# A change to a kernel

A Trainium2 kernel in Tile. Each change is traced through the code before it is run; then its result is given, and at the end why.

## The inputs

From the reference program:

~~~python
D_MODEL = 1024
BATCH = 1
SEQ = 1024
DEPTH = 1
DEC_BATCH = 1
DEC_SEQ = 32
PAST_LEN = 512
CHUNK = 64
N_PREV_CHUNKS = 8
BAND_PAST = N_PREV_CHUNKS * CHUNK
BAND = BAND_PAST + CHUNK
HEAD_DIM = 64
D_MIX = D_MODEL
D_A = D_MIX // 2
D_B = D_MIX - D_A
N_HEADS_A = D_A // HEAD_DIM
N_HEADS_B = D_B // HEAD_DIM
REL_CLIP = 128
SB_BLOCK = 128
D_PLE = 256
RMS_EPS = 1e-6
D_IN = 4 * D_A + 4 * D_B
ATTN_SCALE = HEAD_DIM ** -0.5
NEG_INF = -1e30
SPLIT_IDX = [int(v) for v in np.cumsum([D_A] * 4 + [D_B] * 4)[:-1]]
kernel_name = "hybrid_band_stickbreaking_stream_step"
_drawn_inputs = setup_inputs
def setup_inputs(seed: int = 0) -> dict:
    key = jax.random.key(seed)
    ks = jax.random.split(key, 16)
    f32 = jnp.float32
    la = min(BAND_PAST, PAST_LEN)
    nrm = lambda k, shape: jax.random.normal(k, shape, f32)
    return {
        "x_prompt": nrm(ks[0], (BATCH, SEQ, D_MODEL)),
        "x_sample": nrm(ks[1], (DEC_BATCH, DEC_SEQ, D_MODEL)),
        "p_prompt": nrm(ks[2], (DEPTH, BATCH, SEQ, D_PLE)),
        "p_sample": nrm(ks[3], (DEPTH, DEC_BATCH, DEC_SEQ, D_PLE)),
        "cache_a_k": nrm(ks[4], (DEPTH, DEC_BATCH, la, N_HEADS_A, HEAD_DIM)),
        "cache_a_v": nrm(ks[5], (DEPTH, DEC_BATCH, la, N_HEADS_A, HEAD_DIM)),
        "cache_b_k": nrm(ks[6], (DEPTH, DEC_BATCH, PAST_LEN, N_HEADS_B, HEAD_DIM)),
        "cache_b_v": nrm(ks[7], (DEPTH, DEC_BATCH, PAST_LEN, N_HEADS_B, HEAD_DIM)),
        "g_pre": 1.0 + 0.05 * nrm(ks[8], (DEPTH, D_MODEL)),
        "w_in": nrm(ks[9], (DEPTH, D_MODEL, D_IN)) * D_MODEL ** -0.5,
        "rel_bias": 0.1 * nrm(ks[10], (DEPTH, N_HEADS_A, 2 * REL_CLIP + 1)),
        "w_out": nrm(ks[11], (DEPTH, D_MIX, D_MODEL)) * D_MIX ** -0.5,
        "g_post": 1.0 + 0.05 * nrm(ks[12], (DEPTH, D_MODEL)),
        "w_ple": nrm(ks[13], (DEPTH, D_PLE, D_MODEL)) * D_PLE ** -0.5,
        "w_ple_gate": nrm(ks[14], (DEPTH, D_MODEL, D_MODEL)) * D_MODEL ** -0.5,
    }
def setup_inputs(seed=0):
    import zlib
    import numpy as np
    out = dict(_drawn_inputs(seed))
    spreads = {}
    factors = {'rel_bias': 6.319}
    for name, (base, spread) in spreads.items():
        noise = np.random.default_rng([zlib.crc32(name.encode()), seed]).standard_normal(out[name].shape)
        drawn = base * np.exp(spread * noise) if base else spread * noise
        out[name] = __import__('jax').numpy.asarray(drawn.astype(out[name].dtype))
    for name, factor in factors.items():
        out[name] = (out[name] * factor).astype(out[name].dtype)
    return out
~~~

## The kernel

This version passes the check below.

~~~python
from contextlib import ExitStack
import concourse.bass as bass
import concourse.tile as tile
from concourse import mybir
from concourse.masks import make_identity
from concourse._compat import with_exitstack
F32 = mybir.dt.float32
F32R = mybir.dt.float32r
AF = mybir.ActivationFunctionType
ALU = mybir.AluOpType
P = 128
D = 1024
SEQ = 1024
NS = 32
T = SEQ + NS
CH = 352
NCH = 3
KD = 8
PAST = 512
HD = 64
NEG = -1e30
EPS = 1e-6
SCALE = HD ** -0.5
NT = 9
def f(ap):
    return ap.bitcast(F32)
@with_exitstack
def stream_step(
    ctx: ExitStack, tc: tile.TileContext,
    x_prompt, x_sample, p_prompt, p_sample,
    cache_a_k, cache_a_v, cache_b_k, cache_b_v,
    g_pre, w_in, rel_bias, w_out, g_post, w_ple, w_gate,
    y_p, y_s, ak_p, av_p, bk_p, bv_p, ak_s, av_s, bk_s, bv_s,
):
    nc = tc.nc
    dma = nc.sync.dma_start
    const = ctx.enter_context(tc.tile_pool(name="const", bufs=1))
    dram = ctx.enter_context(tc.tile_pool(name="scratch", bufs=1, space=bass.MemoryType.DRAM))
    ps = ctx.enter_context(tc.tile_pool(name="ps", bufs=1, space=bass.MemoryType.PSUM))
    PS_BUFS = {"mm": 2, "S": 3, "T": 2, "PV": 1}
    def psum(tag, name):
        return ps.tile([P, 512], F32, tag=tag, name=name, bufs=PS_BUFS[tag])
    o_dr = [dram.tile([8, P, 2 * P], F32, tag=f"o_dr{g}", name=f"o_dr{g}") for g in range(4)]
    os_dr = dram.tile([8, P, NS], F32, tag="os_dr", name="os_dr")
    g_dr = dram.tile([8, P, T], F32, tag="g_dr", name="g_dr")
    r_dr = dram.tile([8, 768], F32, tag="r_dr", name="r_dr")
    ple_dr = dram.tile([T, D], F32, tag="ple_dr", name="ple_dr")
    small = ctx.enter_context(tc.tile_pool(name="small", bufs=1))
    wpool = ctx.enter_context(tc.tile_pool(name="wpool", bufs=1, side="right"))
    top = ExitStack()
    hnp = top.enter_context(tc.tile_pool(name="hnp", bufs=1, side="right"))
    hnh = [hnp.tile([P, KD, CH], F32R, tag=f"hnh{c}", name=f"hnh{c}") for c in range(NCH)]
    hnl = [hnp.tile([P, KD, CH], F32R, tag=f"hnl{c}", name=f"hnl{c}") for c in range(NCH)]
    at2 = top.enter_context(tc.tile_pool(name="at2", bufs=1, side="right"))
    at_stack = ExitStack()
    ident = const.tile([P, P], F32, tag="ident", name="ident")
    make_identity(nc, ident)
    halfp = const.tile([P, 1], F32, tag="halfp", name="halfp")
    nc.gpsimd.memset(halfp, -0.5)
    maskb = const.tile([P, P], F32, tag="maskb", name="maskb")
    nc.gpsimd.memset(maskb, 0.0)
    nc.gpsimd.affine_select(
        out=maskb, in_=maskb, pattern=[[-1, P]], base=0, channel_multiplier=1,
        compare_op=ALU.is_gt, fill=NEG,
    )
    masks = const.tile([P, NS], F32, tag="masks", name="masks")
    qsS = const.tile([P, 4, NS], F32, tag="qsS", name="qsS")
    ksS = const.tile([P, 4, NS], F32, tag="ksS", name="ksS")
    vsT = const.tile([NS, 4, P], F32, tag="vsT", name="vsT")
    at0 = ctx.enter_context(tc.tile_pool(name="at0", bufs=1))
    at = at_stack.enter_context(tc.tile_pool(name="at", bufs=1))
    opnd = [at0, at]
    def rstd_of(ms, name, n):
        r = small.tile([P, 1], F32, tag="rstd", name=name, bufs=4)
        nc.gpsimd.tensor_scalar(r[0:n], ms[0:n], EPS, None, ALU.add)
        nc.gpsimd.tensor_tensor(r[0:n], r[0:n], halfp[0:n], ALU.pow)
        return r
    NAMES = ["qA", "kA", "vA", "gA", "qB", "kB", "vB", "gB"]
    raws, loaded = {}, {}
    def load_w(j):
        if j >= len(order) or j in raws:
            return
        kind, p = order[j]
        c0 = NAMES.index(kind) * 512 + p * P
        raws[j] = []
        for kh in range(2):
            raw = wpool.tile([P, 4, P], F32, tag="wr", name=f"wr_{kind}{p}_{kh}", bufs=4)
            dma(raw, w_in[0, kh * 512:(kh + 1) * 512, c0:c0 + P].rearrange("(k p) c -> p k c", p=P))
            raws[j].append(raw)
    def ensure(j):
        if j >= len(order) or j in loaded:
            return
        load_w(j)
        kind, p = order[j]
        loaded[j] = []
        for kh in range(2):
            raw = raws[j][kh]
            hi = wpool.tile([P, 4, P], F32R, tag="wh", name=f"wh_{kind}{p}_{kh}", bufs=4)
            lo = wpool.tile([P, 4, P], F32R, tag="wl", name=f"wl_{kind}{p}_{kh}", bufs=4)
            nc.vector.tensor_copy(hi, raw)
            nc.gpsimd.tensor_tensor(lo, raw, f(hi), ALU.subtract)
            loaded[j].append((hi, lo))
    def load_x(t):
        n = min(P, T - t * P)
        xt = at.tile([P, D], F32, tag="om", name=f"x{t}", bufs=3)
        dma(xt[0:n], x_prompt[0, t * P:t * P + n, :] if t < 8 else x_sample[0])
        return xt, n
    HALF = [slice(0, 512), slice(512, 1024)]
    TURN = {(1, 0): "S", (1, 1): "S", (2, 0): "S", (2, 1): "PV"}
    def norm_tile(t, xt, n, gp):
        sq = at.tile([P, D], F32, tag="be", name=f"sq{t}", bufs=3)
        ms = small.tile([P, 1], F32, tag="ms", name=f"ms{t}", bufs=4)
        nc.scalar.activation(sq[0:n], xt[0:n], AF.Square, scale=1.0 / 32.0, accum_out=ms[0:n])
        r = rstd_of(ms, f"rs{t}", n)
        for kh in range(2):
            nc.vector.scalar_tensor_tensor(sq[0:n, HALF[kh]], xt[0:n, HALF[kh]], r[0:n], gp[0:n, HALF[kh]], ALU.mult, ALU.mult)
            pt = psum(TURN.get((t, kh), "T"), f"ptx{t}_{kh}")
            for k in range(4):
                nc.tensor.transpose(pt[:, k * P:k * P + n], sq[0:n, (kh * 4 + k) * P:(kh * 4 + k + 1) * P], ident[0:n, 0:n])
            src = pt.rearrange("p (k t) -> p k t", k=4)
            lo_t, end = t * P, t * P + n
            a = lo_t
            while a < end:
                c = a // CH
                b = min(end, (c + 1) * CH)
                dst = (slice(None), slice(kh * 4, kh * 4 + 4), slice(a - c * CH, b - c * CH))
                sv = src[:, :, a - lo_t:b - lo_t]
                nc.scalar.copy(hnh[c][dst], sv)
                nc.vector.tensor_tensor(hnl[c][dst], sv, f(hnh[c][dst]), ALU.subtract)
                a = b
    def bias_rows():
        rb = at.tile([8, 257], F32, tag="om", name="rb", bufs=3)
        dma(rb, rel_bias[0])
        R = at.tile([8, 768], F32, tag="be", name="R", bufs=3)
        nc.gpsimd.memset(R, 0.0)
        nc.vector.tensor_scalar(R[:, 256:768], R[:, 256:768], rb[:, 0:1], None, ALU.add)
        nc.vector.tensor_copy(R[:, 0:256], rb[:, 0:256][:, ::-1])
        dma(r_dr, R)
    def bias_src(h, rows, first, cols):
        base = r_dr[h:h + 1, 640 - first - cols:641 - first]
        return bass.AP(tensor=base.tensor, offset=base.offset, ap=[[1, rows], [1, cols]])
    KDh, KLD, Lq, V2 = {}, {}, {}, {}
    def halves(h):
        return slice(h * HD, (h + 1) * HD), slice((1 - h) * HD, (2 - h) * HD)
    def prep_k(nm, h, st):
        r, o = halves(h)
        kd = opnd[h].tile([P, SEQ], F32R, tag=f"kd{h}", name=f"kd{nm}{h}")
        kl = opnd[h].tile([P, SEQ], F32R, tag=f"kl{h}", name=f"kl{nm}{h}")
        nc.vector.tensor_copy(kd[r], st[r, 0:SEQ])
        nc.vector.tensor_tensor(kl[r], st[r, 0:SEQ], f(kd[r]), ALU.subtract)
        dma(f(kd[o]), f(kd[r]))
        dma(f(kl[o]), f(kl[r]))
        KDh[h], KLD[h] = kd, kl
    def prep_q(nm, h, st):
        r, o = halves(h)
        L = opnd[h].tile([P, SEQ], F32R, tag=f"L{h}", name=f"L{nm}{h}")
        nc.vector.tensor_copy(L[r], st[r, 0:SEQ])
        nc.vector.tensor_tensor(L[o], st[r, 0:SEQ], f(L[r]), ALU.subtract)
        Lq[h] = L
    def prep_v(nm, h, tok):
        r, o = halves(h)
        v2 = opnd[h].tile([P, 8, P], F32R, tag=f"v2{h}", name=f"v2{nm}{h}")
        nc.vector.tensor_copy(v2[:, :, r], tok[:, 0:8, r])
        nc.vector.tensor_tensor(v2[:, :, o], tok[:, 0:8, r], f(v2[:, :, r]), ALU.subtract)
        V2[h] = v2
    def sidx(ab, p):
        return (0 if ab == "A" else 4) + p
    def token_major(ab, p, src, nm, b0):
        out = at2.tile([P, NT, P], F32, tag="tok", name=f"{nm}t{ab}{p}", bufs=2)
        for g0 in range(b0, 8, 4):
            pt = psum("T", f"pt{nm}{ab}{p}_{g0}")
            for b in range(4):
                nc.tensor.transpose(pt[:, b * P:(b + 1) * P], src[:, (g0 + b) * P:(g0 + b + 1) * P], ident)
            nc.scalar.copy(out[:, g0:g0 + 4, :], pt.rearrange("p (b c) -> p b c", b=4))
        pt = psum("T", f"pt{nm}{ab}{p}_s")
        nc.tensor.transpose(pt[0:NS, 0:P], src[:, SEQ:T], ident)
        nc.scalar.copy(out[0:NS, 8, :], pt[0:NS, 0:P])
        return out
    def cache_out(ab, p, tok, o_p, o_s):
        b0 = 4 if ab == "A" else 0
        h2 = slice(2 * p, 2 * p + 2)
        dma(o_p[0, 0, :, h2, :].rearrange("(b p) h d -> p b (h d)", p=P), tok[:, b0:8, :])
        dma(o_s[0, 0, :, h2, :].rearrange("p h d -> p (h d)"), tok[0:NS, 8, :])
    src_of = {}
    def col_steps(j):
        kind, p = order[j]
        ab, k = kind[1], kind[0]
        n = sidx(ab, p)
        box = {}
        steps = []
        def mms(c, part):
            if part == 0:
                if c == 0:
                    ensure(j)
                    ensure(j + 1)
                    if k != "g":
                        box["st"] = at2.tile([P, T], F32, tag="stg", name=f"st{kind}{p}", bufs=3)
                box["acc"] = psum("mm", f"mm_{kind}{p}_{c}")[:, 0:CH]
            acc = box["acc"]
            hi, lo = loaded[j][part // 2]
            for kk in range(part % 2 * 2, part % 2 * 2 + 2):
                kg = part // 2 * 4 + kk
                for q, (a, b) in enumerate(((hi, hnh), (hi, hnl), (lo, hnh))):
                    nc.tensor.matmul(acc, a[:, kk, :], b[c][:, kg, :], start=(kg == 0 and q == 0), stop=(kg == KD - 1 and q == 2))
            if part < 3:
                return
            cs = slice(c * CH, (c + 1) * CH)
            if k == "g":
                sg = at2.tile([P, CH], F32, tag="sg", name=f"sg{kind}{p}_{c}", bufs=2)
                nc.scalar.activation(sg, acc, AF.Sigmoid)
                nc.vector.tensor_tensor(sg, acc, sg, ALU.mult)
                dma(g_dr[n, :, cs], sg)
            elif k == "q":
                nc.scalar.activation(box["st"][:, cs], acc, AF.Copy, scale=SCALE)
            else:
                nc.scalar.copy(box["st"][:, cs], acc)
        for c in range(NCH):
            for part in range(4):
                steps.append((0.9, lambda c=c, part=part: mms(c, part)))
        def after_q():
            src_of["q", ab, p] = box["st"]
            nc.gpsimd.tensor_scalar(qsS[:, n % 4, :], box["st"][:, SEQ:T], 1.0, 1.0, ALU.mult, ALU.mult)
        def after_k():
            src_of["k", ab, p] = box["st"]
            nc.gpsimd.tensor_scalar(ksS[:, n % 4, :], box["st"][:, SEQ:T], 1.0, 1.0, ALU.mult, ALU.mult)
        def out_k():
            tok = token_major(ab, p, box["st"], "k", 4 if ab == "A" else 0)
            cache_out(ab, p, tok, *((ak_p, ak_s) if ab == "A" else (bk_p, bk_s)))
        def after_v():
            tok = token_major(ab, p, box["st"], "v", 0)
            src_of["v", ab, p] = tok
            nc.gpsimd.tensor_scalar(vsT[:, n % 4, :], tok[0:NS, 8, :], 1.0, 1.0, ALU.mult, ALU.mult)
            cache_out(ab, p, tok, *((av_p, av_s) if ab == "A" else (bv_p, bv_s)))
        if k == "q":
            steps.append((0.0, after_q))
        elif k == "k":
            steps.append((0.0, after_k))
            steps.append((1.0, out_k))
        elif k == "v":
            steps.append((1.0, after_v))
        return steps
    def attention(ab, p, h):
        nm = f"{ab}{p}{h}"
        state = {}
        box = {}
        def begin():
            if ab == "A":
                bias = at2.tile([P, 640], F32, tag="bias", name=f"bias{nm}", bufs=2)
                dma(bias, bias_src(2 * p + h, P, 0, 640))
                nc.gpsimd.memset(bias[0:HD, 0:HD], NEG)
                nc.gpsimd.memset(bias[HD:P, 576:640], NEG)
                box["bias"] = bias
        def lo_block(i):
            return max(0, i - 4) if ab == "A" else 0
        def scores(i):
            L, kd, kl = Lq[h], KDh[h], KLD[h]
            b0 = lo_block(i)
            n = (i + 1 - b0) * P
            k0 = b0 * P
            cut = [0, n] if n <= 512 else [0, n // 2, n]
            w0 = at.tile([P, SEQ + 1], F32, tag="om", name=f"om{nm}_{i}", bufs=3)
            w1 = at.tile([P, SEQ], F32, tag="be", name=f"be{nm}_{i}", bufs=3)
            pieces = []
            for j in range(len(cut) - 1):
                s = psum("S", f"S{nm}_{i}_{j}")[:, 0:cut[j + 1] - cut[j]]
                lhs = L[:, i * P:(i + 1) * P]
                ks = slice(k0 + cut[j], k0 + cut[j + 1])
                nc.tensor.matmul(s, lhs, kd[:, ks], start=True, stop=False)
                nc.tensor.matmul(s, lhs, kl[:, ks], start=False, stop=True)
                pieces.append((cut[j], cut[j + 1], s))
            if ab == "B":
                a, b, s = pieces[-1]
                dg = s[:, b - a - P:b - a]
                nc.vector.tensor_tensor(dg, dg, maskb, ALU.add)
                nc.gpsimd.memset(w0[:, n:n + 1], 1.0)
                for a, b, s in pieces:
                    nc.scalar.activation(w0[:, a:b], s, AF.Sigmoid, scale=-1.0)
                for a, b, s in pieces:
                    nc.scalar.activation(w1[:, a:b], s, AF.Sigmoid)
                rev = w0[:, 1:n + 1][:, ::-1]
                nc.vector.tensor_tensor_scan(rev, rev, rev, 1.0, ALU.mult, ALU.bypass)
                nc.gpsimd.tensor_tensor(w1[:, 0:n], w1[:, 0:n], w0[:, 1:n + 1], ALU.mult)
            else:
                m = small.tile([P, 4], F32, tag="stat", name=f"stat{nm}_{i}", bufs=6)
                for j, (a, b, s) in enumerate(pieces):
                    nc.vector.tensor_tensor_reduce(
                        w0[:, a:b], s, box["bias"][:, n - b:n - a][:, ::-1], 1.0,
                        -3e38 if j == 0 else m[:, j - 1:j], ALU.add, ALU.max, m[:, j:j + 1])
                last = len(pieces) - 1
                nc.vector.tensor_scalar(m[:, 2:3], m[:, last:last + 1], -1.0, None, ALU.mult)
                nc.scalar.activation(w1[:, 0:n], w0[:, 0:n], AF.Exp, bias=m[:, 2:3], accum_out=m[:, 3:4])
                nc.vector.reciprocal(m[:, 3:4], m[:, 3:4])
                nc.gpsimd.tensor_scalar(w1[:, 0:n], w1[:, 0:n], m[:, 3:4], 1.0, ALU.mult, ALU.mult)
            state[i] = w1
        wT = {}
        def weights_t(i):
            g, q = i // 2, (i % 2) * P
            gb = lo_block(2 * g)
            if g not in wT:
                ng = 2 * g + 2 - gb
                wT[g] = [
                    (at.tile([P, 4, 2 * P], F32R, tag="wTh", name=f"wTh{nm}_{g}_{j}", bufs=4),
                     at.tile([P, 4, 2 * P], F32R, tag="wTl", name=f"wTl{nm}_{g}_{j}", bufs=4))
                    for j in range((ng + 3) // 4)
                ]
            b0 = lo_block(i)
            w1 = state.pop(i)
            b = b0
            while b <= i:
                j = (b - gb) // 4
                e = min(i + 1, gb + 4 * (j + 1))
                m = e - b
                pt = psum("T", f"ptw{nm}_{i}_{j}")
                for x in range(m):
                    nc.tensor.transpose(pt[:, x * P:(x + 1) * P], w1[:, (b - b0 + x) * P:(b - b0 + x + 1) * P], ident)
                hi, lo = wT[g][j]
                o = b - gb - 4 * j
                src = pt[:, 0:m * P].rearrange("p (b c) -> p b c", b=m)
                nc.scalar.copy(hi[:, o:o + m, q:q + P], src)
                nc.vector.tensor_tensor(lo[:, o:o + m, q:q + P], src, f(hi[:, o:o + m, q:q + P]), ALU.subtract)
                b = e
        def values(g):
            v2 = V2[h]
            gb = lo_block(2 * g)
            acc = psum("PV", f"PV{nm}_{g}")[:, 0:2 * P]
            order = [2 * g] + [b for b in range(gb, 2 * g + 2) if b != 2 * g]
            n = 0
            for b in order:
                c0 = P if b > 2 * g else 0
                c1 = P if b < lo_block(2 * g + 1) else 2 * P
                for half in range(2):
                    w = wT[g][(b - gb) // 4][half]
                    nc.tensor.matmul(acc[:, c0:c1], v2[:, b, :], w[:, (b - gb) % 4, c0:c1],
                                     start=(n == 0), stop=(n == 2 * len(order) - 1))
                    n += 1
            r = slice(h * HD, (h + 1) * HD)
            o = slice((1 - h) * HD, (2 - h) * HD)
            ot = at.tile([P, 2 * P], F32, tag="ot", name=f"ot{nm}_{g}", bufs=3)
            nc.scalar.copy(ot[r], acc[o])
            nc.vector.tensor_tensor(ot[r], acc[r], ot[r], ALU.add)
            dma(o_dr[g][sidx(ab, p), r, :], ot[r])
        def cost(i):
            return i + 1 - lo_block(i)
        out = {("B",): (0.0, begin)}
        for i in range(8):
            out["S", i] = (0.107 * cost(i), lambda i=i: scores(i))
            out["T", i] = (0.107 * cost(i), lambda i=i: weights_t(i))
        for g in range(4):
            out["V", g] = (0.107 * (2 * g + 2 - lo_block(2 * g)) * 2, lambda g=g: values(g))
        return out
    def sample_attention(ab, gi):
        nm = f"s{ab}{gi}"
        ck, cv = (cache_a_k, cache_a_v) if ab == "A" else (cache_b_k, cache_b_v)
        h4 = slice(4 * gi, 4 * gi + 4)
        s0 = sidx(ab, 2 * gi)
        m0 = s0 % 4
        NK = PAST + NS
        bx = {}
        def load():
            Kc = at.tile([P, 4, 256], F32, tag="be", name="Kc" + nm, bufs=3)
            dma(Kc, ck[0, 0, :, h4, :].rearrange("(b p) h d -> p b (h d)", p=P))
            if ab == "A":
                bias = at2.tile([P, NK], F32, tag="bias", name="bias" + nm, bufs=2)
                for h in range(4):
                    dma(bias[h * NS:(h + 1) * NS, :], bias_src(4 * gi + h, NS, 0, NK))
                bx["bias"] = bias
            bx["Kc"] = Kc
        def queries():
            Qf = at.tile([P, 2, P], F32, tag="ot", name="Qf" + nm, bufs=3)
            Qh = at.tile([P, 2, P], F32R, tag="ot", name="Qh" + nm, bufs=3)
            Ql = at.tile([P, 2, P], F32R, tag="ot", name="Ql" + nm, bufs=3)
            nc.gpsimd.memset(Qf, 0.0)
            for a in range(2):
                for h in range(2):
                    r = slice(h * HD, (h + 1) * HD)
                    nc.vector.tensor_copy(Qf[r, a, (2 * a + h) * NS:(2 * a + h + 1) * NS], qsS[r, m0 + a, :])
            nc.vector.tensor_copy(Qh, Qf)
            nc.vector.tensor_tensor(Ql, Qf, f(Qh), ALU.subtract)
            Kh = at.tile([P, 2, PAST], F32R, tag="wTh", name="Kh" + nm, bufs=4)
            Kl = at.tile([P, 2, PAST], F32R, tag="wTl", name="Kl" + nm, bufs=4)
            Knh = small.tile([P, 2, NS], F32R, tag="Knh", name="Knh" + nm)
            Knl = small.tile([P, 2, NS], F32R, tag="Knl", name="Knl" + nm)
            for a in range(2):
                pt = psum("T", f"ptk{nm}{a}")
                for b in range(4):
                    nc.tensor.transpose(pt[:, b * P:(b + 1) * P], bx["Kc"][:, b, a * P:(a + 1) * P], ident)
                nc.scalar.copy(Kh[:, a, :], pt)
                nc.vector.tensor_tensor(Kl[:, a, :], pt, f(Kh[:, a, :]), ALU.subtract)
            new = ksS[:, m0:m0 + 2, :]
            nc.vector.tensor_copy(Knh, new)
            nc.vector.tensor_tensor(Knl, new, f(Knh), ALU.subtract)
            bx.update(Qh=Qh, Ql=Ql, Kh=Kh, Kl=Kl, Knh=Knh, Knl=Knl)
        def scores():
            cut = [(0, PAST, "K"), (PAST, NK, "Kn")]
            pieces = []
            for a0, b0, kn in cut:
                s = psum("S", f"S{nm}{kn}")[:, 0:b0 - a0]
                n = 0
                for a in range(2):
                    for q, k in (("Qh", "h"), ("Qh", "l"), ("Ql", "h")):
                        nc.tensor.matmul(s, bx[q][:, a, :], bx[kn + k][:, a, :], start=(n == 0), stop=(n == 5))
                        n += 1
                pieces.append((a0, b0, s))
            w0 = at.tile([P, SEQ + 1], F32, tag="om", name="w0" + nm, bufs=3)
            w1 = at.tile([P, SEQ], F32, tag="be", name="w1" + nm, bufs=3)
            if ab == "B":
                a0, b0, s = pieces[1]
                nc.vector.tensor_tensor(s, s, masks, ALU.add)
                nc.gpsimd.memset(w0[:, NK:NK + 1], 1.0)
                for a0, b0, s in pieces:
                    nc.scalar.activation(w0[:, a0:b0], s, AF.Sigmoid, scale=-1.0)
                for a0, b0, s in pieces:
                    nc.scalar.activation(w1[:, a0:b0], s, AF.Sigmoid)
                rev = w0[:, 1:NK + 1][:, ::-1]
                nc.vector.tensor_tensor_scan(rev, rev, rev, 1.0, ALU.mult, ALU.bypass)
                nc.gpsimd.tensor_tensor(w1[:, 0:NK], w1[:, 0:NK], w0[:, 1:NK + 1], ALU.mult)
            else:
                m = small.tile([P, 4], F32, tag="stat", name="stat" + nm, bufs=6)
                for j, (a0, b0, s) in enumerate(pieces):
                    nc.vector.tensor_tensor_reduce(
                        w0[:, a0:b0], s, bx["bias"][:, NK - b0:NK - a0][:, ::-1], 1.0,
                        -3e38 if j == 0 else m[:, 0:1], ALU.add, ALU.max, m[:, j:j + 1])
                nc.vector.tensor_scalar(m[:, 2:3], m[:, 1:2], -1.0, None, ALU.mult)
                nc.scalar.activation(w1[:, 0:NK], w0[:, 0:NK], AF.Exp, bias=m[:, 2:3], accum_out=m[:, 3:4])
                nc.vector.reciprocal(m[:, 3:4], m[:, 3:4])
                nc.gpsimd.tensor_scalar(w1[:, 0:NK], w1[:, 0:NK], m[:, 3:4], 1.0, ALU.mult, ALU.mult)
            bx["w1"] = w1
            Vc = at.tile([P, 4, 256], F32, tag="be", name="Vc" + nm, bufs=3)
            dma(Vc, cv[0, 0, :, h4, :].rearrange("(b p) h d -> p b (h d)", p=P))
            bx["Vc"] = Vc
        def weights():
            w1 = bx["w1"]
            wh = at.tile([P, 5, P], F32R, tag="wTh", name="wh" + nm, bufs=4)
            wl = at.tile([P, 5, P], F32R, tag="wTl", name="wl" + nm, bufs=4)
            pt = psum("T", f"ptw{nm}")
            for b in range(4):
                nc.tensor.transpose(pt[:, b * P:(b + 1) * P], w1[:, b * P:(b + 1) * P], ident)
            src = pt.rearrange("p (b c) -> p b c", b=4)
            nc.scalar.copy(wh[:, 0:4, :], src)
            nc.vector.tensor_tensor(wl[:, 0:4, :], src, f(wh[:, 0:4, :]), ALU.subtract)
            pt = psum("T", f"ptx{nm}")
            nc.tensor.transpose(pt[0:NS, 0:P], w1[:, PAST:NK], ident)
            nc.scalar.copy(wh[0:NS, 4, :], pt[0:NS, 0:P])
            nc.vector.tensor_tensor(wl[0:NS, 4, :], pt[0:NS, 0:P], f(wh[0:NS, 4, :]), ALU.subtract)
            Vh = at.tile([P, 4, 256], F32R, tag="wTh", name="Vh" + nm, bufs=4)
            Vl = at.tile([P, 4, 256], F32R, tag="wTl", name="Vl" + nm, bufs=4)
            Vnh = small.tile([NS, 256], F32R, tag="Vnh", name="Vnh" + nm)
            Vnl = small.tile([NS, 256], F32R, tag="Vnl", name="Vnl" + nm)
            nc.vector.tensor_copy(Vh, bx["Vc"])
            nc.vector.tensor_tensor(Vl, bx["Vc"], f(Vh), ALU.subtract)
            vn = vsT[:, m0:m0 + 2, :].rearrange("p a c -> p (a c)")
            nc.vector.tensor_copy(Vnh, vn)
            nc.vector.tensor_tensor(Vnl, vn, f(Vnh), ALU.subtract)
            bx.update(wh=wh, wl=wl, Vh=Vh, Vl=Vl, Vnh=Vnh, Vnl=Vnl)
        def values():
            acc = psum("PV", f"PV{nm}")[:, 0:256]
            n = 0
            for b in range(5):
                for w, v in (("wh", "h"), ("wh", "l"), ("wl", "h")):
                    if b < 4:
                        nc.tensor.matmul(acc, bx[w][:, b, :], bx["V" + v][:, b, :], start=(n == 0), stop=False)
                    else:
                        nc.tensor.matmul(acc, bx[w][0:NS, b, :], bx["Vn" + v], start=False, stop=(n == 14))
                    n += 1
            Dg = small.tile([NS, 256], F32, tag="sD", name="D" + nm)
            for h in range(4):
                src = acc[h * NS:(h + 1) * NS, h * HD:(h + 1) * HD]
                (nc.scalar.copy if h % 2 else nc.vector.tensor_copy)(Dg[:, h * HD:(h + 1) * HD], src)
            bx["Dg"] = Dg
        def out():
            pt = psum("T", f"pto{nm}")
            for a in range(2):
                nc.tensor.transpose(pt[:, a * NS:(a + 1) * NS], bx["Dg"][:, a * P:(a + 1) * P], ident[0:NS, 0:NS])
            Os = small.tile([P, 2, NS], F32, tag="sO", name="O" + nm)
            nc.vector.tensor_copy(Os, pt[:, 0:2 * NS].rearrange("p (a q) -> p a q", a=2))
            for a in range(2):
                dma(os_dr[s0 + a], Os[:, a, :])
        return [(0.0, load), (0.9, queries), (2.0, scores), (0.5, weights), (1.6, values), (0.2, out)]
    def load_square(src, k, hi, lo, nm, cols, eng):
        raw = wpool.tile([P, 512], F32, tag="wr", name=f"{nm}r{k}_{cols.start}", bufs=4)
        dma(raw, src[0, k * P:(k + 1) * P, cols])
        nc.vector.tensor_copy(hi, raw)
        eng.tensor_tensor(lo, raw, f(hi), ALU.subtract)
    def rows_of(t):
        return t * P, min(P, T - t * P)
    def ple_steps(load_wo):
        W = {}
        def weights():
            for k in range(2):
                for q in range(2):
                    hi = wpool.tile([P, 512], F32R, tag="wh", name=f"wph{k}{q}", bufs=4)
                    lo = wpool.tile([P, 512], F32R, tag="wl", name=f"wpl{k}{q}", bufs=4)
                    load_square(w_ple, k, hi, lo, "wp", HALF[q], nc.gpsimd)
                    W[k, q] = (hi, lo)
        box = {}
        def inputs(t):
            t0, n = rows_of(t)
            pp = fa.tile([P, 256], F32, tag="pp", name=f"pp{t}", bufs=2)
            dma(pp[0:n], p_prompt[0, 0, t0:t0 + n, :] if t < 8 else p_sample[0, 0])
            pt = psum("T", f"ptp{t}")
            for k in range(2):
                nc.tensor.transpose(pt[:, k * P:k * P + n], pp[0:n, k * P:(k + 1) * P], ident[0:n, 0:n])
            src = pt[:, 0:256].rearrange("p (k t) -> p k t", k=2)[:, :, 0:n]
            ph = fa.tile([P, 2, P], F32R, tag="ph", name=f"ph{t}", bufs=2)
            pl = fa.tile([P, 2, P], F32R, tag="pl", name=f"pl{t}", bufs=2)
            nc.scalar.copy(ph[:, :, 0:n], src)
            nc.vector.tensor_tensor(pl[:, :, 0:n], src, f(ph[:, :, 0:n]), ALU.subtract)
            out = fa.tile([P, D], F32, tag="h1", name=f"ple{t}", bufs=2)
            box[t] = (ph, pl, out)
        def product(t, q):
            t0, n = rows_of(t)
            ph, pl, out = box[t]
            acc = psum("mm", f"ple{t}_{q}")[0:n]
            i = 0
            for k in range(2):
                hi, lo = W[k, q]
                for a, b in ((ph, hi), (ph, lo), (pl, hi)):
                    nc.tensor.matmul(acc, a[:, k, 0:n], b, start=(i == 0), stop=(i == 5))
                    i += 1
            nc.scalar.copy(out[0:n, HALF[q]], acc)
            if q == 1:
                dma(ple_dr[t0:t0 + n, :], out[0:n])
        steps = [(0.0, weights), (0.0, load_wo), (3.0, lambda: inputs(0))]
        for t in range(NT):
            if t + 1 < NT:
                steps.append((0.2, lambda t=t: inputs(t + 1)))
            for q in range(2):
                steps.append((1.3, lambda t=t, q=q: product(t, q)))
        return steps
    pairs = [("A", p) for p in range(4)] + [("B", p) for p in range(4)]
    gates = [("gA", p) for p in range(4)] + [("gB", p) for p in range(4)]
    share = {3: 0, 4: 2, 5: 2, 6: 2, 7: 2}
    order = []
    span = []
    for n in range(-1, 8):
        a = len(order)
        if n < 7:
            ab, p = pairs[n + 1]
            order += [(k + ab, p) for k in "kqv"]
        for _ in range(share.get(n, 0)):
            order.append(gates.pop(0))
        span.append((a, len(order)))
    done = set()
    prep = {}
    for n, (ab, p) in enumerate(pairs):
        for h in range(2):
            for k, fn in (("k", prep_k), ("q", prep_q), ("v", prep_v)):
                prep[n, h, k] = lambda ab=ab, p=p, h=h, k=k, fn=fn: fn(f"{ab}{p}", h, src_of[k, ab, p])
    def prepare():
        for key in list(prep):
            n, h, k = key
            before = ("V", n - 1, h, 3) if k == "v" else ("S", n - 1, h, 7)
            if (k, *pairs[n]) in src_of and (n == 0 or before in done):
                prep.pop(key)()
    def attention_stream():
        units = [(n, h, i) for n in range(8) for h in range(2)
                 for i in (range(7, -1, -1) if (n, h) == (7, 1) else range(8))]
        first_i = {(n, h): 7 if (n, h) == (7, 1) else 0 for n in range(8) for h in range(2)}
        heads = {(n, h): attention(*pairs[n], h) for n in range(8) for h in range(2)}
        seq = {(n, h): [] for n in range(8) for h in range(2)}
        def put(n, key, at_n):
            m, h = key[0], key[1]
            t, fn = heads[m, h][key[2:]]
            name = (key[2], m, h, key[3] if len(key) > 3 else 0)
            def run():
                fn()
                done.add(name)
            need = None
            if key[2] == "S" and key[3] == first_i[m, h]:
                need = [(m, h, "k"), (m, h, "q")]
            if key[2] == "V" and key[3] == first_i[m, h] // 2:
                need = [(m, h, "v")]
            seq[at_n].append((t, run, need))
        for u in range(len(units) + 3):
            at_n = units[min(u, len(units) - 1)][0:2]
            if u >= 2:
                at_n = units[min(u - 2, len(units) - 1)][0:2]
            if u < len(units):
                n, h, i = units[u]
                if i == first_i[n, h]:
                    put(n, (n, h, "B"), at_n)
                put(n, (n, h, "S", i), at_n)
            if 2 <= u < len(units) + 2:
                n, h, i = units[u - 2]
                put(n, (n, h, "T", i), at_n)
            if 3 <= u:
                n, h, i = units[u - 3]
                if i % 2 != first_i[n, h] % 2:
                    put(n, (n, h, "V", i // 2), at_n)
        return seq
    def weave(att, den):
        ta = sum(x[0] for x in att) or 1.0
        td = sum(x[0] for x in den) or 1.0
        ia = idn = 0
        pa = pd = 0.0
        while ia < len(att) or idn < len(den):
            take_a = ia < len(att) and (idn >= len(den) or pa / ta <= pd / td)
            if take_a and att[ia][2] and any(x in prep for x in att[ia][2]):
                assert idn < len(den)
                take_a = False
            if take_a:
                att[ia][1]()
                pa += att[ia][0]
                ia += 1
            else:
                den[idn][1]()
                pd += den[idn][0]
                idn += 1
            prepare()
    SAMPLE_AT = {True: [1, 11, 16, 24, 30, 35], False: [0, 5, 9, 13, 16, 19]}
    def with_sample(att, steps):
        out = list(att)
        for at_, st in reversed(list(zip(SAMPLE_AT[len(att) > 30], steps))):
            out.insert(at_, (st[0], st[1], None))
        return out
    GPRE = at.tile([P, D], F32, tag="wTl", name="gpre", bufs=4)
    xs = {0: load_x(0), 1: load_x(1)}
    dma(GPRE, g_pre[0:1, :].to_broadcast([P, D]))
    xs[2] = load_x(2)
    load_w(0)
    load_w(1)
    for t in range(2):
        norm_tile(t, *xs.pop(t), GPRE)
    ensure(0)
    norm_tile(2, *xs.pop(2), GPRE)
    ensure(1)
    first = [col_steps(j) for j in range(3)]
    for c in range(NCH):
        if c + 1 < NCH:
            for t in range(3 * c + 3, 3 * c + 6):
                norm_tile(t, *load_x(t), GPRE)
        for j in range(2):
            for st in first[j][4 * c:4 * c + 4]:
                st[1]()
    bias_rows()
    for h in range(4):
        dma(masks[h * NS:(h + 1) * NS, :], maskb[0:NS, 0:NS])
    for j in range(2):
        for st in first[j][12:]:
            st[1]()
            prepare()
    for st in first[2]:
        st[1]()
        prepare()
    seq = attention_stream()
    for n in range(8):
        den = []
        for j in range(*span[n + 1]):
            den += col_steps(j)
        att = seq[n, 0] + (seq[n, 1] if n < 7 else [])
        if n % 2 == 1:
            att = with_sample(att, sample_attention(pairs[n][0], pairs[n][1] // 2))
        weave(att, den)
    top.close()
    fa = ctx.enter_context(tc.tile_pool(name="fa", bufs=1, side="right"))
    woh = fa.tile([P, KD, D], F32R, tag="woh", name="woh")
    wol = fa.tile([P, KD, D], F32R, tag="wol", name="wol")
    GP = fa.tile([P, D], F32, tag="GP", name="GP")
    def load_wo():
        for k in range(KD):
            for q in range(2):
                load_square(w_out, k, woh[:, k, HALF[q]], wol[:, k, HALF[q]], "wo", HALF[q], nc.gpsimd)
        dma(GP, g_post[0:1, :].to_broadcast([P, D]))
    weave(seq[7, 1], ple_steps(load_wo))
    at_stack.close()
    fb = ctx.enter_context(tc.tile_pool(name="fb", bufs=1))
    wgh = fb.tile([P, KD, D], F32R, tag="wgh", name="wgh")
    wgl = fb.tile([P, KD, D], F32R, tag="wgl", name="wgl")
    TILES = [7, 6, 5, 8, 4, 3, 2, 1, 0]
    par = {t: x % 2 for x, t in enumerate(TILES)}
    def put_parts(hl, q, src, n):
        up = hl[0][q][:, :, 0:n]
        dn = hl[0][q][:, :, n:2 * n] if n < P else hl[1][q][:, :, 0:n]
        nc.scalar.copy(up, src)
        nc.vector.tensor_tensor(dn, src, f(up), ALU.subtract)
    def product(acc_tag, name, hl, W, n, cols):
        wh, wl = W
        if n == P:
            acc = psum(acc_tag, name)[:, 0:cols.stop - cols.start]
            ops = ((hl[0], wh), (hl[0], wl), (hl[1], wh))
            m = P
        else:
            acc = psum(acc_tag, name)[0:2 * n, 0:cols.stop - cols.start]
            ops = ((hl[0], wh), (hl[0], wl))
            m = 2 * n
        i, last = 0, KD * len(ops) - 1
        for k in range(KD):
            for a, b in ops:
                nc.tensor.matmul(acc, a[k // 4][:, k % 4, 0:m], b[:, k, cols], start=(i == 0), stop=(i == last))
                i += 1
        return acc
    def joined(acc, pool, name, n):
        if n == P:
            return acc
        y = pool.tile([P, 512], F32, tag="join", name=name, bufs=2)
        nc.scalar.copy(y[0:n], acc[n:2 * n])
        nc.vector.tensor_tensor(y[0:n], acc[0:n], y[0:n], ALU.add)
        return y[0:n]
    def out_load(t):
        t0, n = rows_of(t)
        oT = fa.tile([P, KD, P], F32, tag="oT", name=f"oT{t}", bufs=2)
        osrc = o_dr[t // 2][:, :, t % 2 * P:t % 2 * P + P] if t < 8 else os_dr
        dma(oT[:, :, 0:n], osrc.rearrange("k p t -> p k t"))
        xt = fa.tile([P, D], F32, tag="x2", name=f"x2_{t}", bufs=1)
        dma(xt[0:n], x_prompt[0, t0:t0 + n, :] if t < 8 else x_sample[0])
        tags = (("kd0", "kl0"), ("L0", "v20"))[par[t]]
        both = [at0.tile([P, KD, P], F32R, tag=tg, name=f"o{tg}_{t}") for tg in tags]
        hl = [[x[:, 0:4, :], x[:, 4:8, :]] for x in both]
        for q in range(2):
            ks = slice(q * 4, q * 4 + 4)
            gT = fa.tile([P, 4, P], F32, tag="gT", name=f"gT{t}_{q}", bufs=2)
            dma(gT[:, :, 0:n], g_dr[ks, :, t0:t0 + n].rearrange("k p t -> p k t"))
            nc.gpsimd.tensor_tensor(oT[:, ks, 0:n], oT[:, ks, 0:n], gT[:, :, 0:n], ALU.mult)
            put_parts(hl, q, oT[:, ks, 0:n], n)
        return xt, hl
    class Tile:
        pass
    def out_half(o, t, q, xt, hl):
        t0, n = rows_of(t)
        if q == 0:
            o.ms = small.tile([P, 2], F32, tag="ms2", name=f"ms2_{t}", bufs=2)
            o.h1 = fa.tile([P, D], F32, tag="h1", name=f"h1_{t}", bufs=2)
            o.y = []
        y = product("mm", f"y{t}_{q}", hl, (woh, wol), n, HALF[q])
        y = joined(y, fb, f"yj{t}_{q}", n)
        nc.scalar.activation(o.h1[0:n, HALF[q]], y, AF.Square, scale=1.0 / 32.0, accum_out=o.ms[0:n, q:q + 1])
        o.y.append(y)
        if q == 0:
            return
        nc.gpsimd.tensor_tensor(o.ms[0:n, 0:1], o.ms[0:n, 0:1], o.ms[0:n, 1:2], ALU.add)
        r = rstd_of(o.ms[:, 0:1], f"r2_{t}", n)
        for q in range(2):
            nc.vector.scalar_tensor_tensor(o.h1[0:n, HALF[q]], o.y[q], r[0:n], GP[0:n, HALF[q]], ALU.mult, ALU.mult)
            nc.gpsimd.tensor_tensor(o.h1[0:n, HALF[q]], o.h1[0:n, HALF[q]], xt[0:n, HALF[q]], ALU.add)
    def turn(o, t):
        t0, n = rows_of(t)
        o.pl = fb.tile([P, D], F32, tag="pl2", name=f"pl2_{t}", bufs=1)
        dma(o.pl[0:n], ple_dr[t0:t0 + n, :])
        o.parts = [[wpool.tile([P, 4, P], F32R, tag=tg, name=f"h{tg}{t}_{q}", bufs=4) for q in range(2)] for tg in ("wh", "wl")]
        for q in range(2):
            pt = psum("T", f"pth{t}_{q}")
            for k in range(4):
                nc.tensor.transpose(pt[:, k * P:k * P + n], o.h1[0:n, (q * 4 + k) * P:(q * 4 + k + 1) * P], ident[0:n, 0:n])
            src = pt.rearrange("p (k t) -> p k t", k=4)[:, :, 0:n]
            put_parts(o.parts, q, src, n)
    def gate_out(o, t, last):
        t0, n = rows_of(t)
        step = 256 if last else 512
        for c0 in range(0, D, step):
            cols = slice(c0, c0 + step)
            ot = fb.tile([P, 512], F32, tag="o2", name=f"o2_{t}_{c0}", bufs=2)[0:n, 0:step]
            gt = product("S", f"gt{t}_{c0}", o.parts, (wgh, wgl), n, cols)
            gt = joined(gt, fb, f"gj{t}_{c0}", n)
            nc.scalar.activation(ot, gt, AF.Sigmoid)
            nc.vector.tensor_tensor(ot, ot, o.pl[0:n, cols], ALU.mult)
            eng = nc.vector if last else nc.gpsimd
            eng.tensor_tensor(ot, ot, o.h1[0:n, cols], ALU.add)
            dma(y_p[0, t0:t0 + n, cols] if t < 8 else y_s[0][:, cols], ot)
    nxt = out_load(TILES[0])
    for k in range(KD):
        for q in range(2):
            load_square(w_gate, k, wgh[:, k, HALF[q]], wgl[:, k, HALF[q]], "wg", HALF[q], nc.gpsimd if q else nc.vector)
    prev = None
    for x, t in enumerate(TILES):
        cur = nxt
        if x + 1 < NT:
            nxt = out_load(TILES[x + 1])
        o = Tile()
        out_half(o, t, 0, *cur)
        if prev is not None:
            turn(*prev)
        out_half(o, t, 1, *cur)
        if prev is not None:
            gate_out(*prev, False)
        prev = (o, t)
    turn(*prev)
    gate_out(*prev, True)
_INS = [
    "x_prompt", "x_sample", "p_prompt", "p_sample",
    "cache_a_k", "cache_a_v", "cache_b_k", "cache_b_v",
    "g_pre", "w_in", "rel_bias", "w_out", "g_post", "w_ple", "w_ple_gate",
]
_OUTS = [
    (1, 1024, 1024), (1, 32, 1024),
    (1, 1, 512, 8, 64), (1, 1, 512, 8, 64),
    (1, 1, 1024, 8, 64), (1, 1, 1024, 8, 64),
    (1, 1, 32, 8, 64), (1, 1, 32, 8, 64),
    (1, 1, 32, 8, 64), (1, 1, 32, 8, 64),
]
def kernel(**inputs):
    import numpy as _np
    import concourse.bacc as _bacc
    import concourse.tile as _tile
    from concourse.bass_utils import run_bass_kernel_spmd as _run
    nc = _bacc.Bacc("TRN2", target_bir_lowering=False, num_devices=1, dynamic_dma_scratch_size=1024)
    arrays, args = {}, []
    for name in _INS:
        a = _np.ascontiguousarray(inputs[name])
        arrays[f"in_{name}_dram"] = a
        args.append(nc.dram_tensor(f"in_{name}_dram", a.shape, mybir.dt.from_np(a.dtype), kind="ExternalInput").ap())
    for i, shape in enumerate(_OUTS):
        args.append(nc.dram_tensor(f"out_{i}_dram", shape, F32, kind="ExternalOutput").ap())
    with _tile.TileContext(nc) as tc:
        stream_step(tc, *args)
    r = _run(nc, [arrays], core_ids=[0])
    return tuple(r.results[0][f"out_{i}_dram"] for i in range(len(_OUTS)))
~~~

## The check

Each version is built for the chip and then run in the instruction-level simulator with its race detector on. The run must end, and the outputs must be finite and agree with the reference within bounds. A version can fail by a data race, a semaphore race, a deadlock, NaN or inf, wrong values, a read of memory that it has not written, or a refusal by the build. The simulator fills memory that was never written with NaN and refuses most reads of bytes that still belong to an earlier tile. Tile gives a tile its slot at its first write; tiles of one tag take their slots in the order in which the code first writes them, while other ready work may be reordered; a deadlock over slots is found when the kernel is built.

## Change 1, to the kernel above

~~~diff
--- before.py
+++ after.py
@@ -493,10 +493,16 @@
                     load_square(w_ple, k, hi, lo, "wp", HALF[q], nc.gpsimd)
                     W[k, q] = (hi, lo)
         box = {}
+        pps = {}
+        def load_p(t):
+            t0, n = rows_of(t)
+            pps[t] = fa.tile([P, 256], F32, tag="pp", name=f"pp{t}", bufs=3)
+            dma(pps[t][0:n], p_prompt[0, 0, t0:t0 + n, :] if t < 8 else p_sample[0, 0])
         def inputs(t):
             t0, n = rows_of(t)
-            pp = fa.tile([P, 256], F32, tag="pp", name=f"pp{t}", bufs=2)
-            dma(pp[0:n], p_prompt[0, 0, t0:t0 + n, :] if t < 8 else p_sample[0, 0])
+            pp = pps.pop(t)
+            if t + 2 < NT:
+                load_p(t + 2)
             pt = psum("T", f"ptp{t}")
             for k in range(2):
                 nc.tensor.transpose(pt[:, k * P:k * P + n], pp[0:n, k * P:(k + 1) * P], ident[0:n, 0:n])
@@ -520,7 +526,7 @@
             nc.scalar.copy(out[0:n, HALF[q]], acc)
             if q == 1:
                 dma(ple_dr[t0:t0 + n, :], out[0:n])
-        steps = [(0.0, weights), (0.0, load_wo), (3.0, lambda: inputs(0))]
+        steps = [(0.0, lambda: (load_p(0), load_p(1))), (0.0, weights), (4.0, lambda: None), (0.2, lambda: inputs(0)), (0.0, load_wo)]
         for t in range(NT):
             if t + 1 < NT:
                 steps.append((0.2, lambda t=t: inputs(t + 1)))
@@ -689,10 +695,10 @@
                 nc.tensor.matmul(acc, a[k // 4][:, k % 4, 0:m], b[:, k, cols], start=(i == 0), stop=(i == last))
                 i += 1
         return acc
-    def joined(acc, pool, name, n):
+    def joined(acc, name, n):
         if n == P:
             return acc
-        y = pool.tile([P, 512], F32, tag="join", name=name, bufs=2)
+        y = wpool.tile([P, 512], F32, tag="wr", name=name, bufs=4)
         nc.scalar.copy(y[0:n], acc[n:2 * n])
         nc.vector.tensor_tensor(y[0:n], acc[0:n], y[0:n], ALU.add)
         return y[0:n]
@@ -722,7 +728,7 @@
             o.h1 = fa.tile([P, D], F32, tag="h1", name=f"h1_{t}", bufs=2)
             o.y = []
         y = product("mm", f"y{t}_{q}", hl, (woh, wol), n, HALF[q])
-        y = joined(y, fb, f"yj{t}_{q}", n)
+        y = joined(y, f"yj{t}_{q}", n)
         nc.scalar.activation(o.h1[0:n, HALF[q]], y, AF.Square, scale=1.0 / 32.0, accum_out=o.ms[0:n, q:q + 1])
         o.y.append(y)
         if q == 0:
@@ -748,9 +754,9 @@
         step = 256 if last else 512
         for c0 in range(0, D, step):
             cols = slice(c0, c0 + step)
-            ot = fb.tile([P, 512], F32, tag="o2", name=f"o2_{t}_{c0}", bufs=2)[0:n, 0:step]
+            ot = fb.tile([P, 512], F32, tag="o2", name=f"o2_{t}_{c0}", bufs=3)[0:n, 0:step]
             gt = product("S", f"gt{t}_{c0}", o.parts, (wgh, wgl), n, cols)
-            gt = joined(gt, fb, f"gj{t}_{c0}", n)
+            gt = joined(gt, f"gj{t}_{c0}", n)
             nc.scalar.activation(ot, gt, AF.Sigmoid)
             nc.vector.tensor_tensor(ot, ot, o.pl[0:n, cols], ALU.mult)
             eng = nc.vector if last else nc.gpsimd
~~~

### Trace

**Step 1. Hunks.**
- `load_p`/`pps`: the load of `pp{t}` moves out of `inputs(t)`; tag "pp" in `fa` goes from 2 to 3 buffers (1024 B each).
- `inputs`: takes `pps.pop(t)` and issues `load_p(t + 2)` before its transposes.
- `steps`: a new first step loads tiles 0 and 1; an empty step of cost 4.0 is added; `inputs(0)` now precedes `load_wo`.
- `joined`: loses its pool argument and takes tag "wr" of `wpool` (4 buffers) instead of "join" of `fb`. Both callers are edited.
- `gate_out`: tag "o2" goes from 2 to 3 buffers.

**Step 2. Space while `fa` and `at` coexist.** Is there room for one more "pp" buffer? Bytes per partition, padded to 32:
- `const`: 512+32+512+128+512+512+2048 = 4256.
- `small`: rstd 128, ms 128, stat 192, Knh and Knl 512, Vnh and Vnl 2048, sD 1024, sO 256, ms2 64 = 4352.
- `wpool`: 3 tags × 4 × 2048 = 24576.
- `at0`: 4 × 4096 = 16384.
- `at`: kd1, kl1, L1, v21 16384; om 3 × 4128 = 12384; be 12288; wTh and wTl 32768; ot 3072; total 76896.
- `fa`: woh and wol 65536; GP 4096; pp 3072; ph and pl 4096; h1 8192; oT 8192; x2 4096; gT 4096; total 101376.

The sum is 227840. The Trainium skill gives 224 KiB (229376 B) active per partition, less the DMA descriptor scratch. The kernel sets `dynamic_dma_scratch_size=1024`, which leaves 228352 B. The sum fits with 512 B over, so this is a close fit. Any small reserve of the builder is not printed.

**Step 3. Space in the last phase.** `at` is closed and `fb` opened. `fb` now holds wgh and wgl 65536, pl2 4096 and o2 3 × 2048 = 6144, or 75776; "join" is gone. The total is 4256+4352+24576+16384+101376+75776 = 226720. Before the change, `fb` was 77824 and `fa` 100352, for a total of 227744, and that version builds. The new peak in step 2 is only 96 B above a total already known to fit, which supports the 512 B count.

**Step 4. Rotation of "pp".** Can a load land on a tile still being read, or wait for a later reader?
- The first step writes pp0 and pp1 into two slots.
- `inputs(0)` pops pp0 and writes pp2 into the third slot, with pp0 and pp1 live.
- `inputs(1)` writes pp3. It needs pp0's slot, whose last readers are the transposes of `inputs(0)`, earlier in the code.
- Middle trip, t=5: pp7 takes the slot of pp4, read in `inputs(4)`.
- `inputs(6)` loads pp8 with n = 32 rows from `p_sample[0, 0]`; `inputs(7)` and `inputs(8)` fail `t + 2 < NT` and load nothing.

Every pop finds its key: 0 and 1 come from the first step, and t from `inputs(t - 2)`. Tile 8 has only rows 0–31 written, and only `pp[0:n]` is read. No slot waits on a later instruction.

**Step 5. Step order in `ple_steps`.** Does something read `W`, `box` or the weights before they exist? `weights` fills `W` before any `product`, and `inputs(0)` fills `box[0]` before `product(0, 0)`. `load_wo` writes `woh`, `wol` and `GP`, which outside `load_wo` are first read in `out_half`, after the whole weave. On tag "wr", the four `w_ple` raws come first and the sixteen `w_out` raws follow; each is freed by its own copy and subtract. `inputs(0)` uses no "wr" buffer, so moving it between the two cannot close a loop. The W tiles hold all four "wh" and "wl" slots, while `load_wo` writes hi and lo straight into `woh` and `wol`.

**Step 6. Weave.** The den total becomes 4.0+0.2+1.6+23.4 = 29.2, against 28.0, which shifts the interleaving only. The empty step does nothing and `prepare()` may follow it. Does the shift change what shares PSUM? `inputs` takes one "T" bank and evacuates it in the same step; `product` does the same with "mm". No PSUM tile of these crosses a step, so any interleaving leaves each slot's readers ahead of its next writer. ph and pl have two buffers: `inputs(t + 1)` writes while tile t is live, and `product(t, 1)` ends before `inputs(t + 2)`. "h1" is first written in `product`, so two buffers serve.

**Step 7. Early loads on the sync queue.** pp0 and pp1 go into `fa`, which reuses the bytes of the closed `top` pools. Their DMAs may have to wait for old readers such as the gate matmuls, all traced before `top.close()`. Those readers cannot need a DMA traced later, so a blocked queue head still clears. The release of the old pool's bytes orders the accesses.

**Step 8. `joined` on "wr".** The tile is `[P, 512]` F32, exactly the 2048 B slot. It acts for t = 8 only, where n = 32. The copy takes `acc[32:64]` to `y[0:32]`, then Vector adds a PSUM and an SBUF operand, which is within the rule of one PSUM tensor input. Who else holds "wr" then? The sixteen `w_gate` raws are written earlier in the code and freed by their own conversions. Joined tiles come in the order yj8_0, yj8_1, gj8_0, gj8_512. Both yj tiles live until the `scalar_tensor_tensor` pair at the end of `out_half`; each gj tile lives until its sigmoid. Four tiles in four slots, each waiting only on earlier raws, leave no circular wait. `wpool` is still open.

**Step 9. "o2".** Two halves per ordinary tile, four quarters for the last; the sigmoid writes the slice first, and the output DMA reads only `[0:n, 0:step]`. A third buffer only relaxes waiting.

**Step 10. Weighing.** No ordering, shape or initialisation fault turned up. The riskiest point is the 227840 B peak, closed by `dynamic_dma_scratch_size=1024`, which leaves 228352 B. The riskiest new access is the prefetch of pp(t+2), closed by `bufs=3` with the transposes of t−1 ahead of it in the code. The forecast is a pass, with a refusal for space as the remaining doubt.

Verdict before the run: it passes the check (chance of passing: 89 in 100).

### Result

The version passed the check.

## Why change 1 passed

A near version was refused by the build:

~~~text
ValueError: Not enough space for pool "fb" with 76 kb per partition, max_allocated=0 in MemoryType.SB. There was 75.4375 kb per partition left
  Pool allocated at kernel.py:672
  line 810, in kernel: stream_step(tc, *args)
~~~

From that version to this one:

~~~diff
--- before.py
+++ after.py
@@ -696,8 +696,8 @@
                 i += 1
         return acc
-    def joined(acc, pool, name, n):
+    def joined(acc, name, n):
         if n == P:
             return acc
-        y = pool.tile([P, 512], F32, tag="join", name=name, bufs=2)
+        y = wpool.tile([P, 512], F32, tag="wr", name=name, bufs=4)
         nc.scalar.copy(y[0:n], acc[n:2 * n])
         nc.vector.tensor_tensor(y[0:n], acc[0:n], y[0:n], ALU.add)
@@ -729,5 +729,5 @@
             o.y = []
         y = product("mm", f"y{t}_{q}", hl, (woh, wol), n, HALF[q])
-        y = joined(y, fb, f"yj{t}_{q}", n)
+        y = joined(y, f"yj{t}_{q}", n)
         nc.scalar.activation(o.h1[0:n, HALF[q]], y, AF.Square, scale=1.0 / 32.0, accum_out=o.ms[0:n, q:q + 1])
         o.y.append(y)
@@ -755,7 +755,7 @@
         for c0 in range(0, D, step):
             cols = slice(c0, c0 + step)
-            ot = fb.tile([P, 512], F32, tag="o2", name=f"o2_{t}_{c0}", bufs=2)[0:n, 0:step]
+            ot = fb.tile([P, 512], F32, tag="o2", name=f"o2_{t}_{c0}", bufs=3)[0:n, 0:step]
             gt = product("S", f"gt{t}_{c0}", o.parts, (wgh, wgl), n, cols)
-            gt = joined(gt, fb, f"gj{t}_{c0}", n)
+            gt = joined(gt, f"gj{t}_{c0}", n)
             nc.scalar.activation(ot, gt, AF.Sigmoid)
             nc.vector.tensor_tensor(ot, ot, o.pl[0:n, cols], ALU.mult)
~~~

The resource that the change strains is SBUF space. The message about the near version gives the figures: pool "fb" needed 76 KiB per partition and 75.4375 KiB were left.

The lines that differ explain the 76 KiB. There `fb` held `wgh` and `wgl` (65536 B), "pl2" (4096), "o2" with two buffers (4096) and "join" with two buffers (4096), which is 77824 B against 77248 left. It was 576 B over.

In this version `y = wpool.tile([P, 512], F32, tag="wr", name=name, bufs=4)` puts the joined rows into slots that `wpool` already reserves. That removes 4096 B from `fb`, and the third "o2" buffer adds back 2048. `fb` is then 75776 B and fits with 1472 B over.

The third `pp` buffer costs 1024 B, and it stands in both versions. With `pp` at two buffers 78272 B would be left, so the earlier kernel kept "join" with 448 B to spare.

Reuse of "wr" is safe in the code. Only t = 8 takes the path, its four tiles follow the sixteen `w_gate` raws, and each raw is freed by its own copy and subtract.

On a chip. No chip run of this version is shown, and a pass in the simulator leaves that open.

The trace in hindsight. The forecast was right. Steps 2, 3 and 8 decided it: the byte totals, "join" leaving `fb`, and the "wr" slots.

Step 2 is false in "leaves 228352 B" and "fits with 512 B over". The message's 77248 B left, plus the trace's 150944 B for the other pools, gives 228192 B, so the margin of the 227840 B peak is 352 B. Step 3's "supports the 512 B count" fails with it: the earlier total only shows that 227744 B fit. Step 10 repeats 228352.

Step 2 left the builder's reserve open; the message bounds it, and the pass settles that both peaks fit. Step 7 rests on unprinted placement of the `fa` bytes; the simulator run showed no race there.

To carry over. When a change adds a buffer to one pool in a nearly full SBUF, add up every phase in which that pool coexists with others, and check that a tile moved to an existing tag fits the slot and leaves no circular wait.
